# A change to a kernel

A Trainium2 kernel in Tile. Each change is traced through the code before it is run; then its result is given, and at the end why.

## The inputs

From the reference program:

~~~python
D_MODEL = 2048
BATCH = 1
SEQ = 256
DEPTH = 1
N_MEM = 256
RET_HEADS = 8
RET_QK_DIM = 128
RET_V_DIM = 256
D_RET_QK = RET_HEADS * RET_QK_DIM
D_RET_V = RET_HEADS * RET_V_DIM
RET_CHUNK = 128
RNN_WIDTH = D_MODEL
RNN_BLOCKS = 16
RNN_BLOCK = RNN_WIDTH // RNN_BLOCKS
RNN_CONV = 4
RG_C = 8.0
XA_HEADS = 4
XA_HEAD_DIM = D_MODEL // XA_HEADS
D_FF = 5632
FFN_CONV = 3
ROPE_BASE = 10000.0
NORM_EPS = 1e-6
GN_EPS = 1e-5
MAX_POS_OFFSET = 1024
kernel_name = "hybrid_retention_rglru_gated_merge"
~~~

The reference program's inputs, by name, type and shape:

~~~text
x: float32 [1, 256, 2048]
mem: float32 [1, 256, 2048]
positions: int32 [1, 256]
norm_mix_w: float32 [1, 2048]
w_in: float32 [1, 2048, 14336]
ret_gn_w: float32 [1, 2048]
rnn_conv_w: float32 [1, 4, 2048]
rnn_conv_b: float32 [1, 2048]
rg_w_a: float32 [1, 16, 128, 128]
rg_b_a: float32 [1, 2048]
rg_w_x: float32 [1, 16, 128, 128]
rg_b_x: float32 [1, 2048]
rg_lambda: float32 [1, 2048]
w_proj_ret: float32 [1, 2048, 2048]
w_proj_rnn: float32 [1, 2048, 2048]
w_mix_out: float32 [1, 2048, 2048]
norm_xa_w: float32 [1, 2048]
norm_mem_w: float32 [1, 2048]
xa_w_q: float32 [1, 2048, 2048]
xa_w_k: float32 [1, 2048, 2048]
xa_w_v: float32 [1, 2048, 2048]
xa_w_o: float32 [1, 2048, 2048]
norm_ffn_w: float32 [1, 2048]
ffn_w_up: float32 [1, 2048, 11264]
ffn_conv_w: float32 [1, 3, 11264]
ffn_conv_b: float32 [1, 11264]
ffn_w_down: float32 [1, 5632, 2048]
final_norm_w: float32 [2048]
~~~

## The kernel

This version passes the check below. Parts that the changes do not touch are left out, as marked.

~~~python
from contextlib import ExitStack, nullcontext
import numpy as np
import concourse.bass as bass
import concourse.tile as tile
from concourse import mybir
from concourse._compat import with_exitstack
F32 = mybir.dt.float32
F32R = mybir.dt.float32r
I32 = mybir.dt.int32
U16 = mybir.dt.uint16
AF = mybir.ActivationFunctionType
ALU = mybir.AluOpType
AX = mybir.AxisListType
P = 128
D = 2048
S = 256
NT = D // P
HEADS = 8
DK = 128
DV = 256
XH = 4
XD = D // XH
FF = 5632
NF = FF // P
BW = 512
KC = 4
KH = 2
RAW_BUFS = 3
PART_BUFS = 6
AHEAD = 2
WARM = 7
FREE = 300
RG_WAIT = 3
EPS = 1e-6
GN_EPS = 1e-5
FF_PARTS = [4, 4, 3]
EARLY = [2, 2, 4, 4, 4]
O_Q, O_K, O_V, O_G = 0, 1024, 2048, 4096
O_XR, O_YR, O_GA, O_GB = 6144, 8192, 10240, 12288
C_INVF, C_SIGN, C_DEC = 0, 1, 2
C_WIDTH = C_DEC + HEADS * S
def constants():
    c = np.zeros((P, C_WIDTH), np.float32)
    half = DK // 2
    inv = np.float32(10000.0) ** (
        -np.arange(half, dtype=np.float32) * np.float32(2.0) / np.float32(DK)
    )
    c[:, C_INVF] = np.concatenate([inv, inv])
    c[:, C_SIGN] = np.where(np.arange(P) < half, 1.0, -1.0)
    rel = np.arange(S, dtype=np.float64)[None, :] - np.arange(P, dtype=np.float64)[:, None]
    for h in range(HEADS):
        lg = np.log1p(-(2.0 ** (-5.0 - h)))
        dec = np.where(rel >= 0, np.exp(lg * np.maximum(rel, 0.0)), 0.0) * DK**-0.5
        c[:, C_DEC + h * S : C_DEC + (h + 1) * S] = dec
    return c
def weight_plan():
    plan = []
    for g in range(2):
        for c in (O_Q, O_K):
            plan += [("w_in", 0, NT, c + g * BW), ("w_in", 0, NT, O_V + g * 1024 + (c == O_K) * BW)]
        plan += [("w_in", 0, NT, O_G + g * 1024 + b * BW) for b in range(2)]
    for b in range(4):
        plan += [("w_in", 0, NT, c + b * BW) for c in (O_XR, O_YR)]
    gates = [("w_in", 0, NT, O_GB + b * BW) for b in range(4)]
    sums = [("w_proj_rnn", 0, NT, b * BW) for b in range(4)]
    plan += [gates[0]] + [one for b in range(3) for one in (gates[b + 1], sums[b])] + [sums[3]]
    for b in range(4):
        plan += [("w_in", 0, NT, O_GA + b * BW), ("w_proj_ret", 0, NT, b * BW)]
    plan += [("w_mix_out", 0, NT, b * BW) for b in range(4)]
    plan += [(w, 0, NT, b * BW) for b in range(4) for w in ("xa_w_k", "xa_w_q")]
    plan += [(w, 0, NT, b * BW) for w in ("xa_w_v", "xa_w_o") for b in range(4)]
    for kind, *a in ff_plan():
        if kind == "down":
            plan += [("ffn_w_down", a[0] * BW, 4 * a[1], b * BW) for b in range(4)]
        else:
            plan.append(("ffn_w_up", 0, NT, (0 if kind == "gate" else FF) + a[0] * BW))
    return plan
def gate_up_at():
    return [w for w, *_ in weight_plan()].index("ffn_w_up")
def ff_plan():
    out, b0 = [], 0
    for nb_ in FF_PARTS:
        ups = [(kind, b) for b in range(b0, b0 + nb_) for kind in ("gate", "value")]
        if b0:
            ups[1:1] = [("down",) + before]
        out += ups
        before = (b0, nb_)
        b0 += nb_
    return out + [("down",) + before]
def pieces(i, nk):
    sizes = EARLY if i < 2 else [KC] * (nk // KC)
    return [(sum(sizes[:j]), n) for j, n in enumerate(sizes)]
def in_turn(products):
    return [c for o in products for c in o[:-1]] + [o[-1] for o in products]
def weight_stream():
    out = [
        [(w, row + k * P, n, c) for k, n in pieces(i, nk)]
        for i, (w, row, nk, c) in enumerate(weight_plan())
    ]
    out[:2] = [[one for pair in zip(*out[:2]) for one in pair]]
    out[-4:-1] = [in_turn(out[-4:-1])]
    for w in ("w_mix_out", "xa_w_o"):
        i = [c[0][0] for c in out].index(w)
        out[i : i + 2] = [in_turn(out[i : i + 2])]
    return [one for chunks in out for one in chunks]
def chunk(inputs, name, row, n, c):
    w = np.asarray(inputs[name])[0][row : row + n * P, c : c + BW].reshape(n, P, BW)
    return w.transpose(1, 0, 2)
def weights_in_order(inputs):
    out = [chunk(inputs, *one).reshape(-1) for one in weight_stream()[1:]]
    return np.concatenate(out)
@with_exitstack
def hybrid_layer(
    ctx: ExitStack,
    tc: tile.TileContext,
    x: bass.AP,
# ... lines 117 to 127 left out
    out: bass.AP,
):
    nc = tc.nc
    act, dve, pe, pool, sp = nc.scalar, nc.vector, nc.tensor, nc.gpsimd, nc.sync
    cp = ctx.enter_context(tc.tile_pool(name="cp", bufs=1))
    wp = ctx.enter_context(tc.tile_pool(name="wp", bufs=2))
    bp = ctx.enter_context(tc.tile_pool(name="bp", bufs=27))
    tp = ctx.enter_context(tc.tile_pool(name="tp", bufs=10))
    sp_ = ctx.enter_context(tc.tile_pool(name="sp", bufs=2))
    pm = ctx.enter_context(tc.tile_pool(name="pm", bufs=3, space=bass.MemoryType.PSUM))
    px = ctx.enter_context(tc.tile_pool(name="px", bufs=2, space=bass.MemoryType.PSUM))
    count = [0]
    def nm(s):
        count[0] += 1
        return f"{s}_{count[0]}"
    def big(shape, dt=F32, s="b"):
        return bp.tile(shape, dt, tag="big", name=nm(s))
    def tmp(s="t"):
        return tp.tile([P, 2, S], F32, tag="tmp", name=nm(s))
    def acc():
        return pm.tile([P, 2, BW], F32, tag="acc", name=nm("acc"))
    def small(shape=(P, 2, S)):
        return px.tile(list(shape), F32, tag="sm", name=nm("sm"))
    def load_rows(src, c, cs=slice(0, BW), t=None):
        if t is None:
            t = big([P, 2, BW], s="nat")
        rows = src[0].rearrange("(t p) d -> p t d", p=P)
        sp.dma_start(out=t[:, :, cs], in_=rows[:, :, c * BW + cs.start : c * BW + cs.stop])
        return t
    def load(out, in_, pin):
        i = sp.dma_start(out=out, in_=in_)
        if pin:
            tc.keep_in_program_order(i)
    def load_half(src, i):
        t = big([P, 2 * BW], s="nat")
        load(t, src[0, i // 2 * P : (i // 2 + 1) * P, i % 2 * 2 * BW : (i % 2 + 1) * 2 * BW], src is x)
        return t
    NF2 = 2 * NF
    pa = cp.tile([P, P], F32, name="pa")
    pb = cp.tile([P, 80], F32, name="pb")
    pf = cp.tile([P, 4, NF2], F32, name="pf")
    cid = cp.tile([P, C_DEC], F32, name="cid")
    invf = cid[:, C_INVF : C_INVF + 1]
    sign = cid[:, C_SIGN : C_SIGN + 1]
    ones = cp.tile([P, P], F32, name="ones")
    dve.memset(ones, 1.0)
    mhalf = cp.tile([P, 8], F32, name="mhalf")
    dve.memset(mhalf, -0.5)
    early = sp_.tile([P, 1], F32, tag="pt3", bufs=2, name="early")
    act.activation(early, ones[:, 0:1], AF.Identity, scale=ones[:, 1:2])
    warm = px.tile([P, 2, S], F32, tag="sm", name="warm")
    for _ in range(WARM):
        pe.matmul(warm[:, 0, 0:P], ones, ones, start=True, stop=True)
    def mm(*a, **k):
        tc.keep_in_program_order(pe.matmul(*a, **k))
    plan = weight_plan()
    stream = weight_stream()
    ahead, taken, gemms = [], [0], [0]
    xin = []
    def load_x(n):
        while len(xin) < n:
            xin.append(load_half(x, len(xin)))
    at, scale0, split = [0], [], []
    landed = []
    def behind_of(t, by):
        tc.keep_in_program_order(pool.tensor_copy(t[:, 0, 0:1], by))
    behind = []
    in_order = {len(EARLY) * 2 + sum(a[2] // KC for a in plan[2 : gate_up_at() + 1]) + 1}
    def prefetch(n):
        while len(ahead) < n and taken[0] < len(stream):
            i = taken[0]
            name, row, nk, c = stream[i]
            taken[0] += 1
            if i == 0:
                both = wp.tile([P, KC, BW], F32, tag="raw", bufs=RAW_BUFS, name=nm("raw"))
                flat = both.rearrange("p k n -> p (k n)")[:, 0 : NT + KH * (S + BW)]
                cut = NT + S + BW
                for cs in (slice(0, cut), slice(cut, NT + KH * (S + BW))):
                    load(flat[:, cs], head[:, cs], True)
                both = flat[:, NT:].rearrange("p (k n) -> p k n", k=KH)
                scale0.append(flat[:, 0:NT])
                landed.append(flat[:, 0:1])
                raw = both[:, :, S:]
                xs.raw.append(both[:, :, 0:S])
            else:
                size = nk * P * BW
                src = wall[at[0] : at[0] + size].rearrange("(p k n) -> p k n", p=P, k=nk)
                at[0] += size
            if i == 0:
                pass
            elif i < 4:
                raw = big([P, KH, BW], s="raw")
                if i == 1:
                    landed.append(raw[:, 0, 0:1])
                elif i == 2:
                    behind_of(raw, landed[0])
                    tc.keep_in_program_order(pool.tensor_copy(pa[:, 0:NT], scale0[0]))
            else:
                raw = wp.tile([P, KC, BW], F32, tag="raw", bufs=RAW_BUFS, name=nm("raw"))
            k2 = row // (KH * P)
            early = i < 2 * len(EARLY)
            own = early and i % 2 == 0
            cuts = () if i == 0 else range(0, nk + 1, KH) if i < 6 else (0, nk)
            if own:
                xs.load(k2 + 1)
            for a, b in zip(cuts, cuts[1:]):
                with tc.issue_after(behind[-1]) if i in in_order else nullcontext():
                    load(raw[:, a:b, :], src[:, a:b, :], early)
                if own and a == 0:
                    xs.load(k2 + nk // KH)
            if i >= 6:
                load_x(min(4, 2 * i - 11))
            if i == 8:
                load(cid, consts[:, 0:C_DEC], True)
                load(pa[:, 16:P], by_feature[:, 16:P], True)
                load(pb, by_feature[:, P : P + 80], True)
            if i == 13:
                load(pf.rearrange("p a n -> p (a n)"), by_feature[:, P + 80 :], True)
            if i in (8, 9):
                for b in (2 * i - 16, 2 * i - 15):
                    sum_squares(xin[b], ss0, b)
            parts = []
            for k in range(0, nk, KH):
                if own:
                    xs[k2 + k // KH]
                hi = wp.tile([P, KH, BW], F32R, tag="hi", bufs=PART_BUFS, name=nm("hi"))
                lo = wp.tile([P, KH, BW], F32R, tag="lo", bufs=PART_BUFS, name=nm("lo"))
                for cs in (slice(k, k + 1), slice(k + 1, k + 2)) if i < 4 else (slice(k, k + KH),):
                    ds = slice(cs.start - k, cs.stop - k)
                    if i == 0 and cs.start == 0:
                        dve.tensor_copy(hi[:, ds], raw[:, cs, :])
                    else:
                        act.copy(hi[:, ds], raw[:, cs, :])
                    with tc.issue_after(split[cs.start]) if i == 0 else nullcontext():
                        dve.tensor_tensor(
                            out=lo[:, ds], in0=raw[:, cs, :], in1=hi[:, ds].bitcast(F32), op=ALU.subtract
                        )
                parts.append((hi, lo))
            ahead.append(((row, c), parts))
    pending, step = [], [0]
    def later(n, fn):
        pending.append((step[0] + n + 1, fn))
    def chunks(nk, w, row, c):
        i = gemms[0]
        assert plan[i] == (w, row, nk, c), (i, w, row, nk, c)
        gemms[0] += 1
        for k, n in pieces(i, nk):
            prefetch(1)
            (r_, c_), parts = ahead.pop(0)
            assert (r_, c_) == (row + k * P, c)
            prefetch(AHEAD)
            yield k, n, parts
            step[0] += 1
            due = [p for p in pending if p[0] <= step[0]]
            pending[:] = [p for p in pending if p[0] > step[0]]
            for _, fn in due:
                fn()
    def ended(steps):
        for a in steps:
            pass
        return a
    def products_n(o, sx, hi, lo, tt, start, stop):
        h = sx[:, tt * P : (tt + 1) * P]
        l = sx[:, S + tt * P : S + (tt + 1) * P]
        mm(o, h, hi, start=start, stop=False)
        mm(o, l, hi, start=False, stop=False)
        yield
        mm(o, h, lo, start=False, stop=stop)
        yield
    def steps_n(w, row, st, nk, col):
        a = acc()
        first = gemms[0] == 0
        for k0, n, parts in chunks(nk, w, row, col):
            def tile_(tt, kk):
                k = k0 + kk
                hi, lo = (t[:, kk % KH, :] for t in parts[kk // KH])
                return products_n(a[:, tt, :], st[k // 2][:, k % 2, :], hi, lo, tt, k == 0, k == nk - 1)
            if first and k0 == 0:
                for kk in range(n):
                    for _ in zip(*(tile_(tt, kk) for tt in range(2))):
                        pass
            else:
                for tt in range(2):
                    for kk in range(n):
                        for _ in tile_(tt, kk):
                            pass
                    if tt == 0 and isinstance(st, Pairs):
                        st[min(NT, k0 + 3 * n) // 2 - 1]
            yield a
    def gemm_n(*args):
        return ended(steps_n(*args))
    def product(o, l, r, start, stop):
        for i, (a, b) in enumerate(((l[0], r[0]), (l[0], r[1]), (l[1], r[0]))):
            mm(o, a, b, start=start and i == 0, stop=stop and i == 2, skip_group_check=True)
    def halves(t, j, cs=slice(0, S)):
        return t[:, j, cs], t[:, j, S + cs.start : S + cs.stop]
    def by_dma(rows, then, wait=1, pin=False):
        planes = big([P, 2, 2, BW], U16, s="pl")
        turned_ = big([P, 2, 4, S], U16, s="pt")
        words = rows.bitcast(U16).rearrange("p t (n h) -> p t h n", h=2)
        for tt in range(2):
            with tc.high_priority(FREE):
                act.copy(planes[:, tt], words[:, tt])
            turning = sp.dma_start_transpose(
                out=turned_.rearrange("p h f s -> p (h f) s")[:, :, tt * P : (tt + 1) * P],
                in_=planes[:, tt].rearrange("p h n -> p (h n)"),
            )
            if pin:
                behind.append(turning.ins)
        def join():
            f = big([P, 4, S], s="f")
            halves_ = f.bitcast(U16).rearrange("p f (s h) -> p h f s", h=2)
            for tt in range(2):
                cs = slice(tt * P, (tt + 1) * P)
                act.copy(halves_[:, :, :, cs], turned_[:, :, :, cs])
            then(f)
        later(wait, join)
    def turned_rows(a, r, then, wait=1, urgent=True):
        rows = big([P, 2, BW], s="rows")
        with tc.high_priority(FREE) if urgent else nullcontext():
            for tt in range(2):
                if r is None:
                    dve.tensor_copy(rows[:, tt, :], a[:, tt, :])
                else:
                    dve.tensor_scalar_mul(rows[:, tt, :], a[:, tt, :], r[:, tt : tt + 1])
        by_dma(rows, then, wait)
    def split_pair(src, scale=None):
        t = big([P, 2, BW], F32R, s="s")
        if scale is None:
            act.copy(t[:, :, 0:S], src)
            dve.tensor_tensor(out=t[:, :, S:BW], in0=src, in1=t[:, :, 0:S].bitcast(F32), op=ALU.subtract)
        else:
            act.mul(t[:, :, 0:S], src, scale)
            dve.scalar_tensor_tensor(
                out=t[:, :, S:BW], in0=src, scalar=scale, in1=t[:, :, 0:S].bitcast(F32),
                op0=ALU.mult, op1=ALU.subtract,
            )
        return t
    def split_rows(a, r):
        hi, lo = (big([P, 2, BW], F32R, s="v") for _ in range(2))
        for tt in range(2):
            c = r[:, tt : tt + 1]
            act.mul(hi[:, tt, :], a[:, tt, :], c)
            dve.scalar_tensor_tensor(
                out=lo[:, tt, :], in0=a[:, tt, :], scalar=c, in1=hi[:, tt, :].bitcast(F32),
                op0=ALU.mult, op1=ALU.subtract,
            )
        return hi, lo
    def split_cols(src, wcol):
        t = big([P, 2, BW], F32R, s="s")
        for j in range(2):
            act.activation(t[:, j, 0:S], src[:, j, :], AF.Identity, scale=wcol(j))
            low = dve.scalar_tensor_tensor(
                out=t[:, j, S:BW], in0=src[:, j, :], scalar=wcol(j), in1=t[:, j, 0:S].bitcast(F32),
                op0=ALU.mult, op1=ALU.subtract,
            )
            if len(split) < KH:
                split.append(low.ins)
        return t
    half_rs0 = cp.tile([P, 2], F32, name="half_rs0")
    def col(t, base):
        return lambda i: t[:, base + i : base + i + 1]
    p_cb = col(pa, 80)
    def p_mix(i):
        return (scale0[0] if i < KH else pa)[:, i : i + 1]
    def p_cw(i, t):
        return pa[:, 16 + i * 16 + t : 17 + i * 16 + t]
    p_xa, p_mem, p_ffn = (col(pb, b) for b in (32, 48, 64))
    def sum_squares(rows, ss, i):
        tc.keep_in_program_order(act.activation(rows, rows, AF.Square, accum_out=ss[:, i // 2, i % 2 : i % 2 + 1]))
    def sums():
        return sp_.tile([P, 2, 4], F32, tag="ss0", name=nm("ss"))
    def rstd_rows(ss):
        var = sp_.tile([P, 2], F32, tag="var", name=nm("var"))
        dve.tensor_reduce(out=var, in_=ss, axis=AX.X, op=ALU.add)
        return rsqrt_small(var, 2, 1.0 / D, EPS)
    ss0 = sums()[:, :, 0:2]
    def rsqrt_small(ap, n, scale, eps):
        v = sp_.tile([P, n], F32, tag="rv", bufs=4, name=nm("rv"))
        dve.tensor_scalar(out=v, in0=ap, scalar1=scale, scalar2=eps, op0=ALU.mult, op1=ALU.add)
        o = sp_.tile([P, n], F32, tag="ro", bufs=5, name=nm("ro"))
        pool.tensor_tensor(out=o, in0=v, in1=mhalf[:, 0:n], op=ALU.pow)
        return o
    class Pairs(list):
        def __init__(self, src, wcol, more):
            self.src, self.wcol, self.more, self.raw = src, wcol, more, []
        def load(self, n):
            while len(self.raw) < n:
                k2 = len(self.raw)
                many = 1 if k2 < 2 else 2
                t = big([P, 2 * many, S], s="xt")
                src = self.src[:, 2 * k2 : 2 * (k2 + many), :]
                if self is xs and k2 == 2:
                    behind_of(t, landed[1])
                load(t, src, self is xs)
                self.raw += [t[:, 2 * i : 2 * i + 2, :] for i in range(many)]
        def __getitem__(self, i):
            while len(self) <= i:
                k2 = len(self)
                self.load(min(NT // 2, k2 + self.more))
                self.append(split_cols(self.raw[k2], lambda j: self.wcol(2 * k2 + j)))
            return list.__getitem__(self, i)
    xs = Pairs(x_t, p_mix, 1)
    q_steps = steps_n("w_in", 0, xs, NT, O_Q)
    v_steps = steps_n("w_in", 0, xs, NT, O_V)
    for _ in EARLY[1:]:
# ... lines 434 to 441 left out
    cos = cp.tile([P, S], F32, name="cos")
    sin = cp.tile([P, S], F32, name="sin")
    TWO_PI = 2.0 * np.pi
# ... lines 445 to 447 left out
    MAGIC = 12582912.0
# ... lines 449 to 464 left out
    def rotated(q):
        cb = cos[:, None, :].to_broadcast([P, 2, S])
        ta, tb = tmp("ta"), tmp("tb")
        dve.tensor_tensor(out=ta, in0=q, in1=cb, op=ALU.mult)
        for lo_, hi_ in ((0, 64), (64, 128)):
            dve.tensor_tensor(
                out=tb[lo_:hi_], in0=q[64 - lo_ : 128 - lo_],
                in1=sin[64 - lo_ : 128 - lo_, None, :].to_broadcast([64, 2, S]), op=ALU.mult,
            )
        dve.tensor_add(ta, ta, tb)
        return split_pair(ta)
    ret, words = [], []
    def split_head(h):
        f = words[h // 2][:, 2 * (h % 2) : 2 * (h % 2) + 2, :]
        ret.append(split_cols(f, lambda j: half_gn[:, 2 * h + j : 2 * h + j + 1]))
    def retain(g, qr, kr, vs, dec, gates):
        stats = sp_.tile([P, 8, 2], F32, tag="mv", name=nm("mv"))
        raws = []
        def scores(hh):
# ... lines 484 to 488 left out
            pr_ = tp.tile([P, 384], F32, tag="pret", bufs=2, name=nm("pret"))
            dve.tensor_tensor(out=pr_[:, 0:S], in0=sc[:, 0:S], in1=dec[:, hh, :], op=ALU.mult)
            dve.tensor_tensor(out=pr_[:, S:384], in0=sc[:, S:384], in1=dec[:, hh, 0:P], op=ALU.mult)
            phi, plo = (tp.tile([P, 384], F32R, tag="tmp", name=nm("ps")) for _ in range(2))
# ... lines 493 to 495 left out
        def values(hh, phi, plo):
# ... lines 497 to 503 left out
            bn = sp_.tile([P, 2, 6], F32, tag="bn", name=nm("bn"))
# ... lines 505 to 524 left out
            def two_heads(i):
                rows = big([P, 2, BW], s="rows")
                for hh in (2 * i, 2 * i + 1):
                    for tt in range(2):
                        c = (hh % 2) * DV
                        act.mul(rows[:, tt, c : c + DV], raws[hh][:, tt, :], rstd[:, hh, tt : tt + 1])
                by_dma(rows, words.append, 4)
# ... lines 532 to 539 left out
            def rotate_both(f, o=turned[b]):
                o.append(rotated(f[:, 0:2, :]))
                later(0, lambda: o.append(rotated(f[:, 2:4, :])))
# ... lines 543 to 552 left out
        gates = []
# ... lines 554 to 562 left out
    def sm16(s):
        return cp.tile([P, 16], F32, name=s)
# ... lines 565 to 585 left out
    rnn = []
    def parts_of(src, copy, minus):
        hi, lo = (big(list(src.shape), F32R, s="rp") for _ in range(2))
        copy(hi, src)
        minus.tensor_tensor(out=lo, in0=src, in1=hi.bitcast(F32), op=ALU.subtract)
        return hi, lo
    def recur(b, wparts, xparts, xr, pr, aa, tt_, ti):
        for j in (2 * pr, 2 * pr + 1):
# ... lines 594 to 600 left out
            tr = tp.tile([P, S], F32, tag="tr", bufs=2, name=nm("tr"))
# ... lines 602 to 623 left out
    for b in range(4):
        rgw = big([P, 2, 4, P], s="rgw")
        for i, src in enumerate((rg_w_a, rg_w_x)):
            sp.dma_start(out=rgw[:, i], in_=src[0, 4 * b : 4 * b + 4].rearrange("g i j -> i g j"))
        xr, wparts = {}, []
        later(2, lambda wparts=wparts, rgw=rgw: wparts.extend(parts_of(rgw, pool.tensor_copy, pool)))
        def conv_x(f, b=b, xr=xr, wparts=wparts):
            xr[0] = big([P, 4, S], s="xr")
            for j in range(4):
# ... lines 633 to 635 left out
                for s in range(1, 4):
                    dve.scalar_tensor_tensor(
                        out=y[:, s:S], in0=z[:, 0 : S - s], scalar=p_cw(3 - s, t), in1=y[:, s:S],
                        op0=ALU.mult, op1=ALU.add,
                    )
            three, xparts = [], parts_of(xr[0], act.copy, dve)
            def both(pr):
                if pr == 0:
                    three.extend(big([P, 4, S], s=n) for n in ("aa", "tt", "ti"))
                recur(b, wparts, xparts, xr[0], pr, *three)
            for pr in range(2):
                later(RG_WAIT + pr, lambda pr=pr: both(pr))
        def gelu_y(f, xr=xr):
            for pr in range(2):
                y = f[:, 2 * pr : 2 * pr + 2, :]
                y2, th = tmp("y2"), tmp("yt")
                act.activation(y2, y, AF.Square)
                dve.tensor_scalar(out=y2, in0=y2, scalar1=0.044715 * K0, scalar2=K0, op0=ALU.mult, op1=ALU.add)
                dve.tensor_tensor(out=y2, in0=y2, in1=y, op=ALU.mult)
                act.activation(th, y2, AF.Tanh)
                dve.scalar_tensor_tensor(out=y, in0=th, scalar=1.0, in1=y, op0=ALU.add, op1=ALU.mult)
            for pr in range(2):
                o = tmp("rn")
                cs = slice(2 * pr, 2 * pr + 2)
                dve.tensor_tensor(out=o, in0=xr[0][:, cs, :], in1=f[:, cs, :], op=ALU.mult)
                rnn.append(split_pair(o, 0.5))
        turned_rows(gemm_n("w_in", 0, xs, NT, O_XR + b * BW), rs0, conv_x)
        turned_rows(gemm_n("w_in", 0, xs, NT, O_YR + b * BW), rs0, gelu_y, 6)
    def gate(c0, b):
        a = gemm_n("w_in", 0, xs, NT, c0 + b * BW)
        t = tp.tile([P, 2, BW], F32, tag="sig", bufs=2, name=nm("sig"))
        for tt in range(2):
            act.activation(t[:, tt, :], a[:, tt, :], AF.Tanh, scale=half_rs0[:, tt : tt + 1])
        return t
    def gated(t, w, st, b, o):
        z = gemm_n(w, 0, st, NT, b * BW)
        dve.scalar_tensor_tensor(out=o, in0=t, scalar=1.0, in1=z, op0=ALU.add, op1=ALU.mult)
        return o
    merged = []
    def turn_merged(f):
        for pr in range(2):
            merged.append(split_pair(f[:, 2 * pr : 2 * pr + 2, :], 0.5))
    mb, t = [], gate(O_GB, 0)
    for b in range(4):
        t, t_b = gate(O_GB, b + 1) if b < 3 else None, t
        mb.append(gated(t_b, "w_proj_rnn", rnn, b, big([P, 2, BW], s="mb")))
    for h in range(HEADS):
        later(h // 2, lambda h=h: split_head(h))
    for b in range(4):
        m = gated(gate(O_GA, b), "w_proj_ret", ret, b, big([P, 2, BW], s="m"))
        dve.tensor_add(m, m, mb[b])
        by_dma(m, turn_merged, 1 if b < 3 else 3)
    hrow = [load_rows(x, c) for c in range(4)]
    mnat = [load_half(mem, i) for i in range(4)]
    ms = Pairs(mem_t, p_mem, 3)
    def residual(w, st, out, wcol, steps=None):
        ss = sums()
        products = [steps_n(w, 0, st, NT, b * BW) for b in range(4)]
        for b in range(4):
            if steps:
                steps(b)
            if b == 0:
                for one in products[:2]:
                    for _ in range(NT // KC - 1):
                        next(one)
            h = hrow[b]
            dve.tensor_add(h, h, ended(products[b]))
            by_dma(h, lambda f, b=b: turn(f, b, out, wcol), 1 + (b == 1), b == 3 and steps is None)
            if b < 2:
                later(2 + b, lambda h=h, b=b: squares(h, ss, b))
            else:
                squares(h, ss, b)
        return ss
    def turn(f, b, out, wcol):
        for pr in range(2):
            out.append(split_cols(f[:, 2 * pr : 2 * pr + 2, :], lambda j: wcol(4 * b + 2 * pr + j)))
    def squares(y, ss, i):
        for tt in range(2):
            square(y[:, tt, :], ss[:, tt, i : i + 1])
    def square(y, o):
        junk = tp.tile([P, BW], F32, tag="tmp", name=nm("junk"))
        act.activation(junk[:, 0 : y.shape[1]], y, AF.Square, accum_out=o)
    rsms = []
    def memory_steps(b):
        if b == 0:
            ss = sums()[:, :, 0:2]
            for c in range(4):
                later(c, lambda c=c: sum_squares(mnat[c], ss, c))
            later(4, lambda: rsms.append(rstd_rows(ss)))
        if b == 2:
            ms.load(2)
            for k2 in range(4):
                later(2 + k2, lambda k2=k2: ms[k2])
    h1s = []
    ss1 = residual("w_mix_out", merged, h1s, p_xa, memory_steps)
    lscale = sp_.tile([P, 2], F32, tag="ls", name="lscale")
    dve.tensor_scalar_mul(lscale, rstd_rows(ss1), float(XD**-0.5))
    pTs, probs = [], []
    def softmax(b, q, k):
        lg = small()
        for tt in range(2):
# ... lines 737 to 741 left out
        mx, nb, sm, rsm = (sp_.tile([P, 2], F32, tag=f"sx{i}", name=nm("sx")) for i in range(4))
# ... lines 743 to 747 left out
        for tt in range(2):
# ... lines 749 to 753 left out
        for tt in range(2):
# ... lines 755 to 757 left out
    def split_block(f):
        return [split_pair(f[:, 2 * pr : 2 * pr + 2, :]) for pr in range(2)]
    def key_query(b):
        ks = []
        turned_rows(gemm_n("xa_w_k", 0, ms, NT, b * BW), rsms[0], lambda f: ks.extend(split_block(f)))
        def query(f):
            qs = split_block(f)
            later(1, lambda: softmax(b, qs, ks))
        turned_rows(gemm_n("xa_w_q", 0, h1s, NT, b * BW), None, query)
# ... lines 767 to 769 left out
    def attend(b, v):
        phi, plo = (tp.tile([P, 2, S], F32R, tag="tmp", name=nm("ps")) for _ in range(2))
        act.copy(phi, pTs[b])
        dve.tensor_tensor(out=plo, in0=pTs[b], in1=phi.bitcast(F32), op=ALU.subtract)
        a = acc()
        for tt in range(2):
            cs = slice(tt * P, (tt + 1) * P)
            for kt in range(2):
                product(
                    a[:, tt, :], (phi[:, kt, cs], plo[:, kt, cs]), [t[:, kt, :] for t in v], kt == 0, kt == 1
                )
        turned_rows(a, None, lambda f: osp.extend(split_block(f)))
    for b in range(XH):
        v = split_rows(gemm_n("xa_w_v", 0, ms, NT, b * BW), rsms[0])
        later(1, lambda b=b, v=v: attend(b, v))
# ... lines 785 to 787 left out
    def conv(z, t0, dst):
        for j in range(z.shape[1]):
            t = t0 + j
            y = dst[:, j, :]
            act.activation(y, z[:, j, :], AF.Identity, scale=pf[:, 2, t : t + 1], bias=pf[:, 3, t : t + 1])
            for s in range(1, 3):
                dve.scalar_tensor_tensor(
                    out=y[:, s:S], in0=z[:, j, 0 : S - s], scalar=pf[:, 2 - s, t : t + 1], in1=y[:, s:S],
                    op0=ALU.mult, op1=ALU.add,
                )
    def conv_up(c0, b, dst, then):
        def turned(f):
            conv(f, c0 // P + 4 * b, dst)
            then()
        turned_rows(gemm_n("ffn_w_up", 0, h2s, NT, c0 + b * BW), rs2, turned)
    def gate_up(gt, vl, hid):
        for pr in range(2):
            cs = slice(2 * pr, 2 * pr + 2)
            th, o = tmp("ft"), tmp("fo")
            act.activation(th, gt[:, cs, :], AF.Tanh, scale=0.5)
            dve.scalar_tensor_tensor(out=o, in0=th, scalar=1.0, in1=gt[:, cs, :], op0=ALU.add, op1=ALU.mult)
            dve.tensor_tensor(out=o, in0=o, in1=vl[:, cs, :], op=ALU.mult)
            hid.append(split_pair(o, 0.5))
    class Hidden:
        def __init__(self, hid, b0):
            self.hid, self.b0 = hid, b0
        def __getitem__(self, i):
            return self.hid[self.b0 + i // 2][i % 2]
    def down(b0, hid, n, final):
        steps = [steps_n("ffn_w_down", b0 * BW, hid, n, b * BW) for b in range(3 if final else 4)]
        if final:
            for st in steps:
                for _ in range(n // KC - 1):
                    next(st)
        for b, st in enumerate(steps):
            h = hrow[b]
            dve.tensor_add(h, h, ended(st))
            if final:
                finish(b)
        if final:
            last_down(b0, hid, n, 3)
    def last_down(b0, hid, n, b):
        h = hrow[b]
        half = sp_.tile([P, 1], F32, tag="half", bufs=1, name="half")
        dve.memset(half, 0.5)
        accs = [acc() for _ in range(3)]
        parts = [p for _, _, ps in chunks(n, "ffn_w_down", b0 * BW, b * BW) for p in ps]
        def total(o, tt, cs):
            for k in range(n):
                hi, lo = (t[:, k % KH, cs] for t in parts[k // KH])
                for _ in products_n(o, hid[k // 2][:, k % 2, :], hi, lo, tt, k == 0, k == n - 1):
                    pass
        for tt in range(2):
            last = big([P, BW + 1], s="last")
            before = sp_.tile([P, 1], F32, tag="pt3", bufs=2, name=nm("pt3"))
            if tt == 0:
                total(accs[0][:, 0, :], tt, slice(0, BW))
            for c in range(2):
                cs = slice(c * S, (c + 1) * S)
                o = accs[1 + c][:, 0, 0:S] if tt else accs[0][:, 0, cs]
                if tt:
                    total(o, tt, cs)
                y = last[:, c * S : (c + 1) * S + c]
                dve.tensor_add(last[:, cs], h[:, tt, cs], o)
                junk = tp.tile([P, S + 1], F32, tag="tr", bufs=2, name=nm("junk"))
                dve.scalar_tensor_tensor(
                    out=junk[:, 0 : S + c], in0=y, scalar=1.0 / D if c else 1.0, in1=y, op0=ALU.mult, op1=ALU.mult,
                    accum_out=ss3[:, tt, b + c : b + c + 1],
                )
                if c == 0:
                    dve.tensor_reduce(out=before, in_=ss3[:, tt, 0:4], axis=AX.X, op=ALU.add)
                    dve.tensor_scalar_add(before, before, EPS * D)
                    pool.tensor_tensor(out=last[:, BW : BW + 1], in0=before, in1=half, op=ALU.pow)
                    dve.tensor_tensor(out=last[:, cs], in0=last[:, cs], in1=wfin[1][:, 1, cs], op=ALU.mult)
            r = sp_.tile([P, 1], F32, tag="ro", bufs=5, name=nm("ro"))
            pool.tensor_tensor(out=r, in0=ss3[:, tt, 4:5], in1=mhalf[:, 0:1], op=ALU.pow)
            scaled = wp.tile([P, 4, BW], F32, tag="raw", bufs=RAW_BUFS, name=nm("out"))
            whole = scaled.rearrange("p c n -> p (c n)")
            for a in (0, S):
                dve.tensor_scalar_mul(scaled[:, 0, a : a + S], hrow[0][:, tt, a : a + S], r)
            act.mul(scaled[:, 1, :], hrow[1][:, tt, :], r)
            dve.tensor_scalar_mul(scaled[:, 2, :], hrow[2][:, tt, :], r)
            act.mul(scaled[:, 3, 0:S], last[:, 0:S], r)
            dve.scalar_tensor_tensor(
                out=scaled[:, 3, S:BW], in0=last[:, S:BW], scalar=r, in1=wfin[1][:, 1, S:BW],
                op0=ALU.mult, op1=ALU.mult,
            )
            for cs in (slice(0, S), slice(S, 2 * BW), slice(2 * BW, D)):
                sp.dma_start(out=out[0, tt * P : (tt + 1) * P, cs], in_=whole[:, cs])
    ss3 = sp_.tile([P, 2, 5], F32, tag="ss3", bufs=1, name="ss3")
    def finish(b):
        for tt in range(2):
            y = hrow[b][:, tt, :]
            square(y, ss3[:, tt, b : b + 1])
            dve.tensor_tensor(out=y, in0=y, in1=wfin[b // 2][:, b % 2, :], op=ALU.mult)
    hid, gts = {}, {}
    for kind, b, *n in ff_plan():
        if kind == "gate":
            gts[b] = big([P, 4, S], s="fg")
            conv_up(0, b, gts[b], lambda: None)
        elif kind == "value":
            vl = big([P, 4, S], s="fv")
            conv_up(FF, b, vl, lambda b=b, vl=vl: gate_up(gts[b], vl, hid.setdefault(b, [])))
        else:
            final = b + n[0] == NF // 4
            if final:
                wfin = []
                for i in range(2):
                    t = big([P, 2, BW], s="wf")
                    sp.dma_start(
                        out=t.rearrange("p a n -> p (a n)"),
                        in_=final_norm_w[i * 1024 : (i + 1) * 1024].partition_broadcast(P),
                    )
                    wfin.append(t)
            down(b, Hidden(hid, b), 4 * n[0], final)
_INS = ["x", "mem", "positions", "rg_w_a", "rg_w_x", "final_norm_w"]
_BY_FEATURE = [
    "norm_mix_w", "rnn_conv_w", "rnn_conv_b", "rg_b_a", "rg_b_x",
    "rg_lambda", "ret_gn_w", "norm_xa_w", "norm_mem_w", "norm_ffn_w", "ffn_conv_w", "ffn_conv_b",
]
def kernel(**inputs):
    import concourse.bacc as bacc
    from concourse.bass_utils import run_bass_kernel_spmd
    nc = bacc.Bacc("TRN2", target_bir_lowering=False, num_devices=1, dynamic_dma_scratch_size=1024)
    arrays, args = {}, []
    given = {name: np.ascontiguousarray(inputs[name]) for name in _INS}
    given["wall"] = weights_in_order(inputs)
    given["consts"] = constants()
    given["head"] = None
    for name in ("x", "mem"):
        by_feature = given[name][0].T.reshape(NT, P, S)
        given[name + "_t"] = np.ascontiguousarray(by_feature.transpose(1, 0, 2))
    first = chunk(inputs, *weight_stream()[0])
    first = np.concatenate([given["x_t"][:, 0:KH], first], axis=2).reshape(P, -1)
    scale = np.asarray(inputs["norm_mix_w"]).reshape(-1, P).T
    given["head"] = np.ascontiguousarray(np.concatenate([scale, first], axis=1))
    columns = [np.asarray(inputs[name]).reshape(-1, P).T for name in _BY_FEATURE]
    given["by_feature"] = np.ascontiguousarray(np.concatenate(columns, axis=1))
    for name, a in given.items():
        arrays[f"in_{name}"] = a
        args.append(
            nc.dram_tensor(f"in_{name}", a.shape, mybir.dt.from_np(a.dtype), kind="ExternalInput").ap()
        )
    args.append(nc.dram_tensor("out_0", (1, S, D), F32, kind="ExternalOutput").ap())
# ... lines 932 to 936 left out
~~~

## The check

Each version is built for the chip and then run in the instruction-level simulator with its race detector on. The run must end, and the outputs must be finite and agree with the reference within bounds. A version can fail by a data race, a semaphore race, a deadlock, NaN or inf, wrong values, a read of memory that it has not written, or a refusal by the build. The simulator fills memory that was never written with NaN and refuses most reads of bytes that still belong to an earlier tile. Tile gives a tile its slot at its first write; tiles of one tag take their slots in the order in which the code first writes them, while other ready work may be reordered; a deadlock over slots is found when the kernel is built.

## Change 1, to the kernel above

~~~diff
--- before.py
+++ after.py
@@ -35,6 +35,7 @@
 GN_EPS = 1e-5
 FF_PARTS = [4, 4, 3]
 EARLY = [2, 2, 4, 4, 4]
+SEVEN = (1, 3, 5)
 O_Q, O_K, O_V, O_G = 0, 1024, 2048, 4096
 O_XR, O_YR, O_GA, O_GB = 6144, 8192, 10240, 12288
 C_INVF, C_SIGN, C_DEC = 0, 1, 2
@@ -61,16 +62,16 @@
         plan += [("w_in", 0, NT, O_G + g * 1024 + b * BW) for b in range(2)]
     for b in range(4):
         plan += [("w_in", 0, NT, c + b * BW) for c in (O_XR, O_YR)]
-    gates = [("w_in", 0, NT, O_GB + b * BW) for b in range(4)]
-    sums = [("w_proj_rnn", 0, NT, b * BW) for b in range(4)]
-    plan += [gates[0]] + [one for b in range(3) for one in (gates[b + 1], sums[b])] + [sums[3]]
-    for b in range(4):
-        plan += [("w_in", 0, NT, O_GA + b * BW), ("w_proj_ret", 0, NT, b * BW)]
-    plan += [("w_mix_out", 0, NT, b * BW) for b in range(4)]
+    plan += [("w_in", 0, NT, O_GB + b * BW) for b in range(4)]
+    for w, c in (("w_proj_rnn", 0), ("w_in", O_GA), ("w_proj_ret", 0), ("w_mix_out", 0)):
+        plan += [(w, 0, NT, (c + b * BW, c + (b + 1) * BW)) for b in (0, 2)]
     plan += [(w, 0, NT, b * BW) for b in range(4) for w in ("xa_w_k", "xa_w_q")]
-    plan += [(w, 0, NT, b * BW) for w in ("xa_w_v", "xa_w_o") for b in range(4)]
+    plan += [("xa_w_v", 0, NT, b * BW) for b in range(4)]
+    plan += [("xa_w_o", 0, NT, (0, BW))] + [("xa_w_o", 0, NT, b * BW) for b in (2, 3)]
     for kind, *a in ff_plan():
-        if kind == "down":
+        if kind == "down" and sum(a) < NF // 4:
+            plan += [("ffn_w_down", a[0] * BW, 4 * a[1], (b * BW, (b + 1) * BW)) for b in (0, 2)]
+        elif kind == "down":
             plan += [("ffn_w_down", a[0] * BW, 4 * a[1], b * BW) for b in range(4)]
         else:
             plan.append(("ffn_w_up", 0, NT, (0 if kind == "gate" else FF) + a[0] * BW))
@@ -87,23 +88,24 @@
         before = (b0, nb_)
         b0 += nb_
     return out + [("down",) + before]
-def pieces(i, nk):
-    sizes = EARLY if i < 2 else [KC] * (nk // KC)
+def pieces(i, nk, c):
+    sizes = EARLY if i < 2 else [KH] * (nk // KH) if isinstance(c, tuple) else [KC] * (nk // KC)
     return [(sum(sizes[:j]), n) for j, n in enumerate(sizes)]
 def in_turn(products):
     return [c for o in products for c in o[:-1]] + [o[-1] for o in products]
 def weight_stream():
     out = [
-        [(w, row + k * P, n, c) for k, n in pieces(i, nk)]
+        [(w, row + k * P, n, c + (k // KH in SEVEN,) if isinstance(c, tuple) else c) for k, n in pieces(i, nk, c)]
         for i, (w, row, nk, c) in enumerate(weight_plan())
     ]
     out[:2] = [[one for pair in zip(*out[:2]) for one in pair]]
     out[-4:-1] = [in_turn(out[-4:-1])]
-    for w in ("w_mix_out", "xa_w_o"):
-        i = [c[0][0] for c in out].index(w)
-        out[i : i + 2] = [in_turn(out[i : i + 2])]
     return [one for chunks in out for one in chunks]
 def chunk(inputs, name, row, n, c):
+    if isinstance(c, tuple):
+        a, b = (chunk(inputs, name, row, n, one) for one in c[:2])
+        order = (b[:, 0], a[:, 0], b[:, 1], a[:, 1]) if c[2] else (a[:, 0], a[:, 1], b[:, 0], b[:, 1])
+        return np.stack(order, axis=1)
     w = np.asarray(inputs[name])[0][row : row + n * P, c : c + BW].reshape(n, P, BW)
     return w.transpose(1, 0, 2)
 def weights_in_order(inputs):
@@ -131,7 +133,7 @@
     act, dve, pe, pool, sp = nc.scalar, nc.vector, nc.tensor, nc.gpsimd, nc.sync
     cp = ctx.enter_context(tc.tile_pool(name="cp", bufs=1))
     wp = ctx.enter_context(tc.tile_pool(name="wp", bufs=2))
-    bp = ctx.enter_context(tc.tile_pool(name="bp", bufs=27))
+    bp = ctx.enter_context(tc.tile_pool(name="bp", bufs=29))
     tp = ctx.enter_context(tc.tile_pool(name="tp", bufs=10))
     sp_ = ctx.enter_context(tc.tile_pool(name="sp", bufs=2))
     pm = ctx.enter_context(tc.tile_pool(name="pm", bufs=3, space=bass.MemoryType.PSUM))
@@ -192,7 +194,7 @@
     def behind_of(t, by):
         tc.keep_in_program_order(pool.tensor_copy(t[:, 0, 0:1], by))
     behind = []
-    in_order = {len(EARLY) * 2 + sum(a[2] // KC for a in plan[2 : gate_up_at() + 1]) + 1}
+    in_order = {sum(len(pieces(i, a[2], a[3])) for i, a in enumerate(plan[: gate_up_at() + 1])) + 1}
     def prefetch(n):
         while len(ahead) < n and taken[0] < len(stream):
             i = taken[0]
@@ -210,6 +212,8 @@
                 raw = both[:, :, S:]
                 xs.raw.append(both[:, :, 0:S])
             else:
+                if isinstance(c, tuple):
+                    nk *= 2
                 size = nk * P * BW
                 src = wall[at[0] : at[0] + size].rearrange("(p k n) -> p k n", p=P, k=nk)
                 at[0] += size
@@ -246,6 +250,9 @@
             if i in (8, 9):
                 for b in (2 * i - 16, 2 * i - 15):
                     sum_squares(xin[b], ss0, b)
+            if isinstance(c, tuple) and c[2]:
+                ahead.append(((row, c[:2]), seven_parts(raw)))
+                continue
             parts = []
             for k in range(0, nk, KH):
                 if own:
@@ -263,7 +270,23 @@
                             out=lo[:, ds], in0=raw[:, cs, :], in1=hi[:, ds].bitcast(F32), op=ALU.subtract
                         )
                 parts.append((hi, lo))
-            ahead.append(((row, c), parts))
+            ahead.append(((row, c[:2] if isinstance(c, tuple) else c), parts))
+    def weight_parts(src):
+        n = src.shape[1]
+        hi = wp.tile([P, KH, BW], F32R, tag="hi", bufs=PART_BUFS, name=nm("hi"))
+        lo = wp.tile([P, KH, BW], F32R, tag="lo", bufs=PART_BUFS, name=nm("lo"))
+        act.copy(hi[:, 0:n], src)
+        dve.tensor_tensor(out=lo[:, 0:n], in0=src, in1=hi[:, 0:n].bitcast(F32), op=ALU.subtract)
+        return [(hi[:, i, :], lo[:, i, :]) for i in range(n)]
+    def seven_parts(raw):
+        b12, b11, b22, b21 = (raw[:, i, :] for i in range(4))
+        p1, p3 = weight_parts(raw[:, 1:3])
+        (p2,) = weight_parts(raw[:, 3:4])
+        for o, a, b in ((b11, b12, b11), (b12, b12, b22), (b22, b11, b22), (b21, b22, b21)):
+            dve.tensor_tensor(out=o, in0=a, in1=b, op=ALU.add)
+        q3, q1 = weight_parts(raw[:, 0:2])
+        q2, q4 = weight_parts(raw[:, 2:4])
+        return [p1, p3, p2, q1, q3, q2, q4]
     pending, step = [], [0]
     def later(n, fn):
         pending.append((step[0] + n + 1, fn))
@@ -271,7 +294,7 @@
         i = gemms[0]
         assert plan[i] == (w, row, nk, c), (i, w, row, nk, c)
         gemms[0] += 1
-        for k, n in pieces(i, nk):
+        for k, n in pieces(i, nk, c):
             prefetch(1)
             (r_, c_), parts = ahead.pop(0)
             assert (r_, c_) == (row + k * P, c)
@@ -316,6 +339,81 @@
             yield a
     def gemm_n(*args):
         return ended(steps_n(*args))
+    token_sums = {}
+    def sums_of(t):
+        if id(t) not in token_sums:
+            g = big([P, 2, 2, P], s="g")
+            o = big([P, 2, 4, P], F32R, s="ts")
+            s = tmp("tq").rearrange("p a (b n) -> p (a b) n", b=2)
+            flat = g.rearrange("p j i n -> p j (i n)")
+            dve.tensor_tensor(
+                out=flat, in0=t[:, :, 0:S].bitcast(F32), in1=t[:, :, S:BW].bitcast(F32), op=ALU.add
+            )
+            (a11, a21), (a12, a22) = ([g[:, j, i, :] for i in range(2)] for j in range(2))
+            for d, a, b, op in (
+                (0, a21, a22, ALU.subtract), (2, a11, a21, ALU.subtract),
+                (1, s[:, 0, :], a11, ALU.subtract), (3, a12, s[:, 1, :], ALU.add),
+            ):
+                dve.tensor_tensor(out=s[:, d, :], in0=a, in1=b, op=op)
+            act.copy(o[:, 0], s)
+            dve.tensor_tensor(out=o[:, 1], in0=s, in1=o[:, 0].bitcast(F32), op=ALU.subtract)
+            token_sums[id(t)] = (t, o)
+        return token_sums[id(t)][1]
+    def steps_pair(w, row, st, nk, c1, c2):
+        last = max(i for i in SEVEN if i < nk // KH)
+        banks, begun = {}, set()
+        banks["p2"], banks["p4"] = (lambda a: (a[:, 0, :], a[:, 1, :]))(acc())
+        banks["x3"], banks["n"] = (small((P, BW)) for _ in range(2))
+        def rows_of(name, left, right, end):
+            o = banks[name]
+            for i, (a, b) in enumerate(((0, 0), (1, 0), (0, 1))):
+                mm(o, left[a], right[b], start=name not in begun, stop=end and i == 2, skip_group_check=True)
+                begun.add(name)
+        o1 = o2 = None
+        for k0, n, parts in chunks(nk, w, row, (c1, c2)):
+            k2 = k0 // KH
+            for i in SEVEN:
+                if k2 < i <= k2 + 2 and i < nk // KH:
+                    sums_of(st[i])
+            t = st[k2]
+            own = [
+                [(t[:, j, i * P : (i + 1) * P], t[:, j, S + i * P : S + (i + 1) * P]) for j in range(2)]
+                for i in range(2)
+            ]
+            if k2 in SEVEN:
+                if "p1" not in banks:
+                    for a, b in (("p1", "p6"), ("p7", "x5")):
+                        two = acc()
+                        banks[a], banks[b] = two[:, 0, :], two[:, 1, :]
+                ts = sums_of(t)
+                s1, s2, s3, s4 = ((ts[:, 0, i, :], ts[:, 1, i, :]) for i in range(4))
+                lefts = (own[0][0], s4, own[0][1], s1, s3, s2, own[1][1])
+                for name, l, r in zip(("p1", "x3", "p2", "x5", "p7", "p6", "p4"), lefts, parts):
+                    rows_of(name, l, r, k2 == last and name in ("p1", "x5", "p7", "p6"))
+                if k2 == last:
+                    o1, o2 = (big([P, 2, BW], s="o") for _ in range(2))
+                    with tc.high_priority(FREE):
+                        act.copy(o1[:, 0, :], banks["p1"])
+                        for o, a, b, op in (
+                            (o2[:, 0, :], o1[:, 0, :], banks["p6"], ALU.add),
+                            (o1[:, 1, :], o2[:, 0, :], banks["p7"], ALU.add),
+                            (o2[:, 1, :], banks["x5"], o1[:, 1, :], ALU.subtract),
+                            (o2[:, 0, :], banks["x5"], o2[:, 0, :], ALU.subtract),
+                        ):
+                            dve.tensor_tensor(out=o, in0=a, in1=b, op=op)
+            else:
+                end = k0 + n == nk
+                for b, names in enumerate((("p2", "p4"), ("x3", "n"))):
+                    hi, lo = parts[b]
+                    for tt, name in enumerate(names):
+                        for j in range(KH):
+                            rows_of(name, own[tt][j], (hi[:, j, :], lo[:, j, :]), end and j == KH - 1)
+            yield o1, o2
+        with tc.high_priority(FREE):
+            for o, a in ((o1[:, 0, :], "p2"), (o1[:, 1, :], "p4"), (o2[:, 0, :], "x3"), (o2[:, 1, :], "n")):
+                dve.tensor_tensor(out=o, in0=o, in1=banks[a], op=ALU.add)
+    def pair(*args):
+        return ended(steps_pair(*args))
     def product(o, l, r, start, stop):
         for i, (a, b) in enumerate(((l[0], r[0]), (l[0], r[1]), (l[1], r[0]))):
             mm(o, a, b, start=start and i == 0, stop=stop and i == 2, skip_group_check=True)
@@ -661,45 +759,48 @@
                 rnn.append(split_pair(o, 0.5))
         turned_rows(gemm_n("w_in", 0, xs, NT, O_XR + b * BW), rs0, conv_x)
         turned_rows(gemm_n("w_in", 0, xs, NT, O_YR + b * BW), rs0, gelu_y, 6)
-    def gate(c0, b):
-        a = gemm_n("w_in", 0, xs, NT, c0 + b * BW)
-        t = tp.tile([P, 2, BW], F32, tag="sig", bufs=2, name=nm("sig"))
+    def tanh_rows(t, a):
         for tt in range(2):
             act.activation(t[:, tt, :], a[:, tt, :], AF.Tanh, scale=half_rs0[:, tt : tt + 1])
         return t
-    def gated(t, w, st, b, o):
-        z = gemm_n(w, 0, st, NT, b * BW)
-        dve.scalar_tensor_tensor(out=o, in0=t, scalar=1.0, in1=z, op0=ALU.add, op1=ALU.mult)
-        return o
+    def gated(t, z):
+        dve.scalar_tensor_tensor(out=z, in0=t, scalar=1.0, in1=z, op0=ALU.add, op1=ALU.mult)
     merged = []
     def turn_merged(f):
         for pr in range(2):
             merged.append(split_pair(f[:, 2 * pr : 2 * pr + 2, :], 0.5))
-    mb, t = [], gate(O_GB, 0)
-    for b in range(4):
-        t, t_b = gate(O_GB, b + 1) if b < 3 else None, t
-        mb.append(gated(t_b, "w_proj_rnn", rnn, b, big([P, 2, BW], s="mb")))
+    ts = [tanh_rows(big([P, 2, BW], s="sig"), gemm_n("w_in", 0, xs, NT, O_GB + b * BW)) for b in range(4)]
+    mb = []
+    for b in (0, 2):
+        for i, z in enumerate(pair("w_proj_rnn", 0, rnn, NT, b * BW, (b + 1) * BW)):
+            gated(ts[b + i], z)
+            mb.append(z)
     for h in range(HEADS):
-        later(h // 2, lambda h=h: split_head(h))
-    for b in range(4):
-        m = gated(gate(O_GA, b), "w_proj_ret", ret, b, big([P, 2, BW], s="m"))
-        dve.tensor_add(m, m, mb[b])
-        by_dma(m, turn_merged, 1 if b < 3 else 3)
+        later(4 + h, lambda h=h: split_head(h))
+    ts = []
+    for b in (0, 2):
+        ts += [tanh_rows(a, a) for a in pair("w_in", 0, xs, NT, O_GA + b * BW, O_GA + (b + 1) * BW)]
+    for b in (0, 2):
+        for i, m in enumerate(pair("w_proj_ret", 0, ret, NT, b * BW, (b + 1) * BW)):
+            gated(ts[b + i], m)
+            dve.tensor_add(m, m, mb[b + i])
+            by_dma(m, turn_merged, 1 + (b + i == 3))
     hrow = [load_rows(x, c) for c in range(4)]
     mnat = [load_half(mem, i) for i in range(4)]
     ms = Pairs(mem_t, p_mem, 3)
     def residual(w, st, out, wcol, steps=None):
         ss = sums()
-        products = [steps_n(w, 0, st, NT, b * BW) for b in range(4)]
+        sources = []
         for b in range(4):
             if steps:
                 steps(b)
-            if b == 0:
-                for one in products[:2]:
-                    for _ in range(NT // KC - 1):
-                        next(one)
+            if not sources:
+                if b == 0 or steps:
+                    sources += pair(w, 0, st, NT, b * BW, (b + 1) * BW)
+                else:
+                    sources.append(gemm_n(w, 0, st, NT, b * BW))
             h = hrow[b]
-            dve.tensor_add(h, h, ended(products[b]))
+            dve.tensor_add(h, h, sources.pop(0))
             by_dma(h, lambda f, b=b: turn(f, b, out, wcol), 1 + (b == 1), b == 3 and steps is None)
             if b < 2:
                 later(2 + b, lambda h=h, b=b: squares(h, ss, b))
@@ -813,19 +914,20 @@
             self.hid, self.b0 = hid, b0
         def __getitem__(self, i):
             return self.hid[self.b0 + i // 2][i % 2]
-    def down(b0, hid, n, final):
-        steps = [steps_n("ffn_w_down", b0 * BW, hid, n, b * BW) for b in range(3 if final else 4)]
-        if final:
-            for st in steps:
-                for _ in range(n // KC - 1):
-                    next(st)
+    def down(b0, hid, n):
+        for b in (0, 2):
+            for i, z in enumerate(pair("ffn_w_down", b0 * BW, hid, n, b * BW, (b + 1) * BW)):
+                dve.tensor_add(hrow[b + i], hrow[b + i], z)
+    def down_final(b0, hid, n):
+        steps = [steps_n("ffn_w_down", b0 * BW, hid, n, b * BW) for b in range(3)]
+        for st in steps:
+            for _ in range(n // KC - 1):
+                next(st)
         for b, st in enumerate(steps):
             h = hrow[b]
             dve.tensor_add(h, h, ended(st))
-            if final:
-                finish(b)
-        if final:
-            last_down(b0, hid, n, 3)
+            finish(b)
+        last_down(b0, hid, n, 3)
     def last_down(b0, hid, n, b):
         h = hrow[b]
         half = sp_.tile([P, 1], F32, tag="half", bufs=1, name="half")
@@ -899,7 +1001,7 @@
                         in_=final_norm_w[i * 1024 : (i + 1) * 1024].partition_broadcast(P),
                     )
                     wfin.append(t)
-            down(b, Hidden(hid, b), 4 * n[0], final)
+            (down_final if final else down)(b, Hidden(hid, b), 4 * n[0])
 _INS = ["x", "mem", "positions", "rg_w_a", "rg_w_x", "final_norm_w"]
 _BY_FEATURE = [
     "norm_mix_w", "rnn_conv_w", "rnn_conv_b", "rg_b_a", "rg_b_x",
~~~

### Trace

1. Hunks in order.
 - `SEVEN = (1, 3, 5)` is a constant.
 - `weight_plan` turns w_proj_rnn, w_in O_GA, w_proj_ret, w_mix_out, the first two xa_w_o blocks and the non-final ffn_w_down into column pairs.
 - `pieces`, `weight_stream`, `chunk` use two-row-block pieces for pairs, with a flag, and a reordered stack.
 - Pool `bp` goes from 27 to 29.
 - `in_order` counts pieces.
 - `prefetch` doubles `nk` for pairs and adds a branch to `seven_parts`, which uses tags hi, lo and raw.
 - `sums_of` uses tags big and tmp.
 - `steps_pair` uses PSUM tags acc (three tiles) and sm (two), and tag big for outputs.
 - The gate phase drops tag `sig`; `residual` and `down` call `pair`; `down_final` is split off.

2. Space. Two more `big` slots of 2*512*4 = 4096 bytes add 8192 bytes. The removed `sig` tag had bufs=2 of [P,2,512] F32, also 8192 bytes. `g` is 2048 bytes and `o` in `sums_of` is 2*4*128*4 = 4096, so the `big` size does not grow. Net growth is zero.

3. Stream and plan. A pair with nk=16 yields pieces k=0,2,..,14, so eight chunks, k2=0..7. Each has stream nk=2, doubled to 4, hence size 4*P*BW. `chunk` stacks four blocks, so the host bytes match. The queue stores `(row, c[:2])`, and `chunks` is called with `(c1, c2)`, so the assertion holds. Flagged chunks are k2=1,3,5. For xa_w_o the plan has one pair, then blocks 2 and 3, and `residual` with steps None does the same.

4. Does the seven-product algebra close? The flagged raw order is B12,B11,B22,B21. After the in-place sums, slot 0 is B12+B22, slot 1 is B11+B12, slot 2 is B11+B12+B22 and slot 3 adds B21. The plain parts of B11, B22 and B21 are taken before those writes. The token sums are s1=A21-A22, s2=s1-A11, s3=A11-A21, s4=A12+s2.
 C11 = p1+p2. C21 = p1+p6+p7+p4, where the B12 and B22 coefficients are s2+s3+A22 = 0, B11 gives A21 and B21 gives A22.
 C22 = x5-(p1+p6+p7)+n = A21*B12+A22*B22 on flagged chunks. C12 = x5-(p1+p6)+x3 = A11*B12+A12*B22. The values are right.

5. Operand rules. Each DVE sum takes at most one PSUM input: `o1[:, 0, :]` with `banks["p6"]`, `banks["x5"]` with an SBUF tile. The Trainium skill's PSUM page says a second PSUM input reads as zeros; that is avoided. Every named accumulator has its own 2 KiB bank, so each single `start` clears no other group.

6. hi/lo slots. At k2=1 the live parts are 4 tiles per tag for the current chunk, 2 for chunk 2 and 4 for chunk 3, against PART_BUFS=6. The later splits wait for chunk 1's matmuls, and those matmuls need only parts split earlier plus sums built at k2=0. No circle arises there.

7. `big` slots in w_proj_rnn: xs 8, rnn 8, words 4, tanh rows 4, sums 3 and outputs 2 make 29, with `g` released before the outputs are written. The second pair has two tanh rows fewer and two mb tiles more, again at most 29. The count is tight but fits. O_GA needs at most xs 8, sums 3, mb 4, outputs 4 and ret 8 = 27 at its end, words being gone.

8. PSUM slots. `pm` has three acc tiles of two banks and `px` two of one bank, eight banks in all. `steps_pair` takes the acc tile holding p2 and p4, call it A0, and both sm tiles at its start. At k2=1 `two = acc()` runs twice: A1 (p1, p6) and A2 (p7, x5). From k2=1 all eight banks belong to the pair. A1 and A2 are read out only under `if k2 == last`, last=5, and A0 only after k2=7. Question: does any `later` callback inside a pair ask for acc or sm?

9. In w_proj_rnn, four gate gemms (16 steps) precede the pair, so the `RG_WAIT + pr` callbacks have run. During O_GA only `split_head` is pending, which uses no PSUM. In w_mix_out the callbacks are `sum_squares`, `rstd_rows`, `ms[k2]`, joins and `squares`, none of them using PSUM. In the ffn_w_down pairs the pending work is conv, also without PSUM.

10. In xa_w_o the preceding loop runs `later(1, lambda b=b, v=v: attend(b, v))` for b=3 after the last xa_w_v gemm. Let the step counter then be T; the entry is due at T+2. The hidden lines between that loop and `conv` (785 to 787) presumably hold the residual call; the plan assertion forces xa_w_o to be the next product.
 - k2=0: matmuls into A0 and the sm tiles. Resuming gives step T+1; nothing is due for attend.
 - k2=1: flagged; A1 and A2 are created and written. Resuming gives step T+2; `attend(3, v)` runs.
 `attend` does `a = acc()` and writes it through `product`, hence `mm`. This is a fourth acc tile while A0, A1 and A2 all still have uses ahead.

11. Can the fourth tile wait harmlessly? Every matmul from `mm` passes through `tc.keep_in_program_order(pe.matmul(*a, **k))`. The first attend matmul therefore stands on the PE before those of k2=2,3,4,5. It needs a slot. A1 and A2 are released by the copies and sums after k2=5's matmuls, and A0 after k2=7's. Those matmuls stand behind attend's. The circle is attend's matmul → slot of A1 → k2=5 matmuls → attend's matmul.
 Data gives a second tie for A0: k2=6 and 7 use `osp[6]` and `osp[7]`, which come from attend(3).

12. Could an older slot save it? The acc of the last xa_w_v gemm is read by `split_rows` and its slot is already counted among the three. The sm tiles are another tag. The old code advanced two products, holding two acc tiles, with the third left for attend; that code fitted. The new pair leaves none.

13. Remaining places: `down_final` holds three acc tiles as before and pends nothing that needs PSUM. `last_down` asks for its three after `ended` releases those. `in_order` now sums piece counts of the prior plan and keeps the meaning of the old sum. Nothing else is found.

14. Weighing: the values, host layout and SBUF space close. The acc-slot circle in xa_w_o follows from the printed lines on any schedule that honours the pinned PE order, and is met while the kernel is built, before any value is computed. The remaining doubt is the exact reach of the pinning. The forecast is a deadlock over PSUM slots.

Verdict before the run: it deadlocks (chance of passing: 10 in 100).

### Result

The version deadlocked.

~~~text
DeadlockException: Deadlock detected!
Tile acc_1806_9764 (needed by I-9765, InstMatmult from kernel.py::184) is waiting for a slot of tag 'acc' of pool 'pm' (bufs=3); all of that tag's slots are held by acc_1779_9658, acc_1802_9737, acc_1803_9738.
Tile hi_1811_9788 (needed by I-9790, InstTensorCopy from kernel.py::267) is waiting for a slot of tag 'hi' of pool 'wp' (bufs=6); all of that tag's slots are held by hi_1783_9663, hi_1785_9667, hi_1791_9707, hi_1793_9711, hi_1795_9719, hi_1797_9723.
Tile raw_1835_9916 (needed by I-9917, InstDMACopy from kernel.py::160) is waiting for a slot of tag 'raw' of pool 'wp' (bufs=3); all of that tag's slots are held by raw_1810_9786, raw_1815_9820, raw_1830_9882.
If the tiles on a line above must be live at the same time, raise bufs= for their tag or give some of them another tag.
  line 1034, in kernel: with tile.TileContext(nc) as tc:
~~~

## Trying a fix

Steps 10 and 11 found it. `acc_1806_9764` is attend(3)'s tile; `acc_1779_9658` is A0, and `acc_1802_9737` and `acc_1803_9738` are A1 and A2. The `hi` and `raw` lines follow from it. A repair must issue attend(3) before A1 and A2 are written.

~~~diff
--- before.py
+++ after.py
@@ -883,5 +883,5 @@
     for b in range(XH):
         v = split_rows(gemm_n("xa_w_v", 0, ms, NT, b * BW), rsms[0])
-        later(1, lambda b=b, v=v: attend(b, v))
+        later(1 if b < XH - 1 else 0, lambda b=b, v=v: attend(b, v))
     h2s = []
     ss2 = residual("xa_w_o", osp, h2s, p_ffn)
~~~

The last attend now falls due at T+1, after k2=0, when only A0 is held. A1 takes the third slot, and A2 waits only for the copy of attend's tile into `rows`, which stands on no later matmul. The join comes at T+3, before `osp[6]` is read. FFN needs about 26 of 29 `big` slots plus short-lived tiles, so a hidden shortage there is the main risk, with numerical bounds next; a pass looks likelier. Chance of passing: 85 in 100.

The patched version passed the check.

The run confirms that the circle is gone and that the `big` slots suffice; the patched version was not run on a chip. The patch cures the fault for the check by one changed delay. It gives up one step of slack between the last `split_rows` and `attend`. "A repair must issue attend(3) before" is too strong: reading A1 and A2 out early enough could also free a slot.

## Why change 1 failed

The rule comes from the code's bufs=3 for tag `acc` and from the message: where a callback inside a pinned matmul sequence takes a tile, that tile and those of the tag that only later pinned matmuls can free must fit the slots together, because a pinned matmul cannot let later ones pass to free one. The patched version uses four `acc` tiles in the same stretch and passes, since attend's tile is read out before A2 needs a slot. Before the change, the `next` calls resumed the first product twice, so `attend` wrote its tile while one product tile was held, before the second product took its own.

On a chip. The build stops while the instructions are being ordered, so no program exists and nothing reaches a chip.

The trace in hindsight. The forecast was right. Steps 8, 10 and 11 decided it. Step 10 rested on left-out lines for the call of `residual` ("presumably"); the patch's context lines print that call, directly after the loop. Step 14's doubt about the reach of the pinning is settled by the stop. Step 12 says "holding two acc tiles, with the third left for attend": at that moment the old code held one. Step 6's counts for hi fit the message: by their names, the six held are the two of chunk 2 and the four of chunk 3, those of chunk 1 having been released. The patched version passed, so the first fault hid no second one that the check finds.

To carry over. When a product is changed to hold more PSUM tiles across its steps, list the deferred callbacks due inside it, count their tiles against bufs at that exact step, and check whether pinned matmul order puts them ahead of the matmuls that free a slot.
